# A change to a kernel

A Trainium2 kernel in Tile. Each change is traced through the code before it is run; then its result is given, and at the end why.

## The inputs

From the reference program:

~~~python
D_MODEL = 1024
BATCH = 1
SEQ = 512
DEPTH = 2
HEAD_DIM = 64
CONV_CH = 256
CONV_K = 31
SC_CH = 256
SC_K = 3
SWA_Q_HEADS = 4
SWA_KV_HEADS = 2
WINDOW = 128
BLOCK = 128
FOX_HEADS = 4
N_BUCKETS = 32
MAX_DISTANCE = 128
D_FF = 2816
N_BRANCH = 4
EPS = 1e-6
NEG_INF = -1e30
SWA_COLS = (SWA_Q_HEADS + 2 * SWA_KV_HEADS) * HEAD_DIM
FOX_COLS = 3 * FOX_HEADS * HEAD_DIM + FOX_HEADS
_SIZES = (CONV_CH, CONV_CH,
          SC_CH, SC_CH, SC_CH,
          SWA_Q_HEADS * HEAD_DIM, SWA_KV_HEADS * HEAD_DIM, SWA_KV_HEADS * HEAD_DIM,
          FOX_HEADS * HEAD_DIM, FOX_HEADS * HEAD_DIM, FOX_HEADS * HEAD_DIM, FOX_HEADS,
          N_BRANCH * D_MODEL)
SPLITS = tuple(int(s) for s in np.cumsum(_SIZES)[:-1])
IN_COLS = int(sum(_SIZES))
kernel_name = "hybrid_gated_conformer_shortconv_swa_fox"
_drawn_inputs = setup_inputs
def setup_inputs(seed: int = 0) -> dict:
    key = jax.random.key(seed)
    ks = jax.random.split(key, 32)
    L, D = DEPTH, D_MODEL
    return {
        "x": _normal(ks[0], (BATCH, SEQ, D), 1.0),
        "rel_bias": _normal(ks[1], (N_BUCKETS, SWA_Q_HEADS), 0.5),
        "ffn1_norm": 1.0 + _normal(ks[2], (L, D), 0.05),
        "ffn1_w_gate": _normal(ks[3], (L, D, D_FF), D ** -0.5),
        "ffn1_w_up": _normal(ks[4], (L, D, D_FF), D ** -0.5),
        "ffn1_w_down": _normal(ks[5], (L, D_FF, D), D_FF ** -0.5),
        "mix_norm": 1.0 + _normal(ks[6], (L, D), 0.05),
        "w_in": _normal(ks[7], (L, D, IN_COLS), D ** -0.5),
        "b_forget": 3.0 + _normal(ks[8], (L, FOX_HEADS), 0.5),
        "conf_dw": _normal(ks[9], (L, CONV_K, CONV_CH), CONV_K ** -0.5),
        "conf_dw_b": _normal(ks[10], (L, CONV_CH), 0.02),
        "conf_ln_g": 1.0 + _normal(ks[11], (L, CONV_CH), 0.05),
        "conf_ln_b": _normal(ks[12], (L, CONV_CH), 0.02),
        "conf_w_out": _normal(ks[13], (L, CONV_CH, D), CONV_CH ** -0.5),
        "sc_conv": _normal(ks[14], (L, SC_K, SC_CH), SC_K ** -0.5),
        "sc_w_out": _normal(ks[15], (L, SC_CH, D), SC_CH ** -0.5),
        "swa_q_norm": 1.0 + _normal(ks[16], (L, HEAD_DIM), 0.05),
        "swa_k_norm": 1.0 + _normal(ks[17], (L, HEAD_DIM), 0.05),
        "swa_sink": _normal(ks[18], (L, SWA_Q_HEADS), 0.5),
        "swa_w_o": _normal(ks[19], (L, SWA_Q_HEADS * HEAD_DIM, D), (SWA_Q_HEADS * HEAD_DIM) ** -0.5),
        "fox_q_norm": 1.0 + _normal(ks[20], (L, HEAD_DIM), 0.05),
        "fox_k_norm": 1.0 + _normal(ks[21], (L, HEAD_DIM), 0.05),
        "fox_w_o": _normal(ks[22], (L, FOX_HEADS * HEAD_DIM, D), (FOX_HEADS * HEAD_DIM) ** -0.5),
        "w_out": _normal(ks[23], (L, D, D), D ** -0.5),
        "ffn2_norm": 1.0 + _normal(ks[24], (L, D), 0.05),
        "ffn2_w_gate": _normal(ks[25], (L, D, D_FF), D ** -0.5),
        "ffn2_w_up": _normal(ks[26], (L, D, D_FF), D ** -0.5),
        "ffn2_w_down": _normal(ks[27], (L, D_FF, D), D_FF ** -0.5),
    }
def setup_inputs(seed=0):
    import zlib
    import numpy as np
    out = dict(_drawn_inputs(seed))
    spreads = {}
    factors = {'conf_dw_b': 3.4,
     'conf_ln_b': 7.088,
     'swa_q_norm': 8.0,
     'swa_k_norm': 8.0,
     'swa_sink': 29.626,
     'fox_q_norm': 6.609,
     'fox_k_norm': 5.872}
    for name, (base, spread) in spreads.items():
        noise = np.random.default_rng([zlib.crc32(name.encode()), seed]).standard_normal(out[name].shape)
        drawn = base * np.exp(spread * noise) if base else spread * noise
        out[name] = __import__('jax').numpy.asarray(drawn.astype(out[name].dtype))
    for name, factor in factors.items():
        out[name] = (out[name] * factor).astype(out[name].dtype)
    return out
~~~

## The kernel

This version passes the check below. Parts that the changes do not touch are left out, as marked.

~~~python
from collections import deque
from contextlib import ExitStack
import numpy as np
import concourse.bass as bass
from concourse import mybir
F32 = mybir.dt.float32
F32R = mybir.dt.float32r
BF16 = mybir.dt.bfloat16
AF = mybir.ActivationFunctionType
ALU = mybir.AluOpType
AX = mybir.AxisListType
P = 128
S = 512
NB = 4
D = 1024
KD = 8
FF = 2816
NF = 22
HALVES = ((0, 12), (12, 22))
EPS = 1e-6
NEG = -1e30
O_N1, O_NM, O_N2 = 0, 8, 16
O_DW = 24
O_DWB = O_DW + 62
O_LNG = O_DWB + 2
O_LNB = O_LNG + 2
O_SC = O_LNB + 2
O_AQ = O_SC + 6
O_AK, O_FQ, O_FK = O_AQ + 1, O_AQ + 2, O_AQ + 3
O_SK = O_AK + 3
O_BF = O_SK + 4
# ... lines 32 to 46 stand in the diff
    sb = ctx.enter_context(tc.tile_pool(name="sb", bufs=1))
    psp = ctx.enter_context(tc.tile_pool(name="ps", bufs=1, space=bass.MemoryType.PSUM))
    uid = [0]
    def T(shape, dt, tag, bufs=1):
        uid[0] += 1
        return sb.tile(shape, dt, tag=tag, bufs=bufs, name=f"{tag}_{uid[0]}")
    def PSM():
        uid[0] += 1
        return psp.tile([P, S], F32, tag="mm", bufs=6, name=f"mm_{uid[0]}")
    def PSB():
        uid[0] += 1
        return psp.tile([P, S], F32, tag="bg", bufs=2, name=f"bg_{uid[0]}")
    def TP():
        return T([P, S], F32, "tp", 5)
    def SM(n):
        return T([P, n], F32, f"sm{n}", 6)
    def LT(i, dt=F32R):
        return T([P, S], dt, f"L{i}")
    def f(ap):
        return ap.bitcast(F32)
    V, A = nc.vector, nc.scalar
    mm = nc.tensor.matmul
    def stt(o, i0, s, i1, a, b):
        V.scalar_tensor_tensor(out=o, in0=i0, scalar=s, in1=i1, op0=a, op1=b)
    def ts(o, i0, s1, s2, a, b=None):
        if b is None:
            V.tensor_scalar(out=o, in0=i0, scalar1=s1, scalar2=None, op0=a)
        else:
            V.tensor_scalar(out=o, in0=i0, scalar1=s1, scalar2=s2, op0=a, op1=b)
# ... lines 76 to 87 stand in the diff
    def cm(i):
        return ct[:, C_M + i:C_M + i + 1]
    def pc(l, o, n=1):
        return pt_[:, l * NPAR + o:l * NPAR + o + n]
    nchunk = wst.shape[0]
# ... lines 93 to 100 stand in the diff
            sched.append(("w", ci))
            ci += 1
        for kc in range(4):
            sched.append(("v", l * 4 + kc))
        for _ in range(n_mix_tail + per_ffn):
            sched.append(("w", ci))
            ci += 1
    assert ci == nchunk
    loaded = deque()
# ... lines 110 to 117 stand in the diff
        src = wst[i] if kind == "w" else wv[i]
        st = T([P, n], F32, "ws", 2)
# ... lines 120 to 128 stand in the diff
        return loaded.popleft()
    def kt(w, c=P):
        return [t.rearrange("p (k c) -> p k c", c=c) for t in w]
    def mm3(ps, w, xx, first, last):
        mm(ps, lhsT=w[0], rhs=xx[0], start=first, stop=False)
        mm(ps, lhsT=w[0], rhs=xx[1], start=False, stop=False)
        mm(ps, lhsT=w[1], rhs=xx[0], start=False, stop=last)
# ... lines 136 to 164 stand in the diff
        else:
# ... lines 166 to 178 stand in the diff
    def proj2(st, wa, pa, wb, pb):
        for k in range(KD):
            for w, ps in ((wa, pa), (wb, pb)):
                mm3(ps, (w[0][:, k, :], w[1][:, k, :]), st.x[k], k == 0, k == KD - 1)
    def down(hs, mg, nk, after):
        pss = [PSM() for _ in range(4)]
        for kc in range(nk):
            w = kt(nextw(), S)
            for c in range(4):
                for kk in range(2):
                    mm3(pss[c], (w[0][:, kk, c * P:(c + 1) * P], w[1][:, kk, c * P:(c + 1) * P]),
# ... lines 190 to 196 stand in the diff
                wg, wu = kt(nextw()), kt(nextw())
# ... lines 198 to 203 stand in the diff
                gs, us = TP(), TP()
                V.tensor_mul(gs, pg, st.rb)
                A.activation(gs, gs, AF.Silu)
                V.tensor_mul(us, pu, st.rb)
                V.tensor_mul(us, us, gs)
                i = 2 * (t - t0)
                h, hl = LT(i), LT(i + 1)
                split(h, hl, us)
                hs.append((h, hl))
            last = hi_ == 1
# ... lines 214 to 224 stand in the diff
    def setup():
        V.tensor_copy(idb, ident)
        V.tensor_copy(cmb, ct[:, C_CM:C_CM + P])
        rt = T([32, 4], F32, "rt")
        nc.gpsimd.dma_start(rt, relb)
        oh = TP()
        nc.gpsimd.dma_start(oh[0:32, 0:384], cst[0:32, C_OH:C_OH + 384])
        ng = TP()
        nc.gpsimd.dma_start(ng[0:4, 0:384], cst[0:4, C_NEG:C_NEG + 384])
        ps = PSB()
        mm(ps[0:4, 0:384], lhsT=rt, rhs=oh[0:32, 0:384], start=True, stop=True)
        br = TP()
        V.tensor_add(br[0:4, 0:384], ps[0:4, 0:384], ng[0:4, 0:384])
        scr = tc.dram_tile([4, P * 385], F32, name="toep")
        dst = bass.AP(tensor=scr.tensor, offset=scr.offset, ap=[[P * 385, 4], [385, P], [1, 384]])
        nc.gpsimd.dma_start(dst, br[0:4, 0:384].rearrange("p (o c) -> p o c", o=1).to_broadcast([4, P, 384]))
# ... lines 241 to 247 stand in the diff
                q.popleft()()
                n -= 1
        cacc = [None, None]
        uu = [None, None]
        def conv_taps(c, j0, j1):
            def go():
                if cacc[c] is None:
                    cacc[c] = T([P, S], F32, f"cacc{c}")
                for j in range(j0, j1):
# ... lines 257 to 263 stand in the diff
        def glu(c, pa, pb):
            sg, ca = TP(), TP()
            V.tensor_mul(sg, pb, rb)
            A.activation(sg, sg, AF.Sigmoid)
            V.tensor_mul(ca, pa, rb)
            u = T([P, 30 + S], F32, f"u{c}")
# ... lines 270 to 277 stand in the diff
            def mean():
                s["a"] = TP()
                V.tensor_add(s["a"], cacc[0], cacc[1])
                ps = PSB()
                mm(ps, lhsT=ones, rhs=s["a"], start=True, stop=True)
                for c in range(2):
                    stt(cacc[c], ps, -4.0, cacc[c], ALU.mult, ALU.add)
            def var():
                q0, q1 = TP(), TP()
                A.activation(q0, cacc[0], AF.Square, scale=2.0)
                A.activation(q1, cacc[1], AF.Square, scale=2.0)
                V.tensor_add(q0, q0, q1)
# ... lines 290 to 296 stand in the diff
                    V.tensor_mul(y, cacc[c], s["r"])
                    ts(y, y, pc(l, O_LNG + c), pc(l, O_LNB + c), ALU.mult, ALU.add)
                    A.activation(sg, y, AF.Sigmoid)
                    V.tensor_mul(y, y, sg)
                    hi, lo = LT(20 + 2 * c), LT(21 + 2 * c)
                    split(hi, lo, y)
# ... lines 303 to 364 stand in the diff
            ab, e, w, t = SM(16), SM(16), SM(16), SM(16)
            ts(ab, z, -1.0, None, ALU.mult)
            V.tensor_tensor(out=ab, in0=ab, in1=z, op=ALU.min)
            A.activation(e, ab, AF.Exp)
            ts(w, e, 1.0, None, ALU.add)
            A.activation(t, w, AF.Ln)
            stt(e, w, -1.0, e, ALU.add, ALU.subtract)
            V.reciprocal(w, w)
            V.tensor_mul(e, e, w)
            V.tensor_sub(t, t, e)
            stt(t, z, 0.0, t, ALU.min, ALU.subtract)
            lg = T([P, NB, 4, 32], F32, "L25")
            V.memset(lg, 0.0)
            t3 = t.rearrange("p (j h o) -> p j h o", j=NB, o=1)
            for c in range(4):
                ts(lg[:, :, :, c:c + 1], t3, 1.0 if c < 2 else -1.0, None, ALU.mult)
            ps = PSB()
            for j in range(NB):
                mm(ps[:, j * P:], lhsT=lg[:, j].rearrange("p h c -> p (h c)"), rhs=tri[:, 0:S - j * P],
                   start=j == 0, stop=j == NB - 1)
            hi, lo = LT(24), TP()
            A.copy(hi, ps)
            V.tensor_sub(lo, ps, f(hi))
            for o, m in ((bq, 0), (bk, 3)):
                t = TP()
                ts(t, lo, cm(m + 1), cm(m + 2), ALU.mult, ALU.add)
                stt(o, f(hi), cm(m), t, ALU.mult, ALU.add)
        fo = [(None, None), (None, None)]
        ptile = {}
        def fox_unit(h, i):
            def go():
                t, r = h // 2, slice(64 * (h % 2), 64 * (h % 2) + 64)
                if i == 0:
                    ptile["h"] = T([P, 2048], F32R, "pth").rearrange("p (q j c) -> p q j c", q=4, j=4)
                    ptile["l"] = T([P, 2048], F32R, "ptl").rearrange("p (q j c) -> p q j c", q=4, j=4)
                    V.memset(f(ptile["h"][:, 2, 3, :]), 0.0)
                    V.memset(f(ptile["l"][:, 2, 3, :]), 0.0)
                W = (i + 1) * P
                N = max(W, 256)
                qs_, hb = slice(i * P, (i + 1) * P), slice(32 * h, 32 * h + 4)
                ps = PSB()
                (qh, ql), (kh, kl) = fq[t], fk[t]
                mm(ps[:, 0:N], lhsT=qh[r, qs_], rhs=kh[r, 0:N], start=True, stop=False)
                mm(ps[:, qs_], lhsT=idb, rhs=cmb, start=False, stop=False)
                mm(ps[:, 0:N], lhsT=qh[r, qs_], rhs=kl[r, 0:N], start=False, stop=False)
                mm(ps[:, 0:N], lhsT=ql[r, qs_], rhs=kh[r, 0:N], start=False, stop=False)
                mm(ps[:, 0:N], lhsT=bq[hb, qs_], rhs=bk[hb, 0:N], start=False, stop=True,
                   tile_position=(32 * h, 0))
                nm, sm = SM(1), SM(1)
                V.tensor_reduce(nm, ps[:, 0:W], AX.X, ALU.max, negate=True)
                p = TP()
                A.activation(p[:, 0:W], ps[:, 0:W], AF.Exp, bias=nm, accum_out=sm)
                V.reciprocal(sm, sm)
                ts(p[:, 0:W], p[:, 0:W], sm, None, ALU.mult)
                pT = PSB()
                for j in range(i + 1):
                    nc.tensor.transpose(pT[:, j * P:(j + 1) * P], p[:, j * P:(j + 1) * P], ident)
                split(ptile["h"][:, i, 0:i + 1, :].rearrange("p j c -> p (j c)"),
                      ptile["l"][:, i, 0:i + 1, :].rearrange("p j c -> p (j c)"), pT[:, 0:W])
            return go
        def fox_out(h):
            def go():
                t, r = h // 2, slice(64 * (h % 2), 64 * (h % 2) + 64)
                if h % 2 == 0:
                    fo[t] = (LT(16 + 2 * t), LT(17 + 2 * t))
                ps = PSB()
                for j in range(NB):
                    q0 = min(j, 2)
                    v0, v1 = (z[:, j, P + t * P:P + (t + 1) * P] for z in (vh, vl))
                    p0, p1 = ptile["h"][:, q0:, j, :], ptile["l"][:, q0:, j, :]
                    o = ps[:, q0 * P:]
                    mm(o, lhsT=v0, rhs=p0, start=j == 0, stop=False)
                    mm(o, lhsT=v0, rhs=p1, start=False, stop=False)
                    mm(o, lhsT=v1, rhs=p0, start=False, stop=j == NB - 1)
                split(fo[t][0][r, :], fo[t][1][r, :], ps[r, :])
            return go
        aq, ak = [], [None]
        so = [(None, None), (None, None)]
        stile = {}
        def swa_unit(pr, n):
            def go():
                if n == 0:
                    stile["h"] = T([P, 2048], F32R, "pth").rearrange("p (h s c) -> p h s c", h=2, s=8)
                    stile["l"] = T([P, 2048], F32R, "ptl").rearrange("p (h s c) -> p h s c", h=2, s=8)
# ... lines 449 to 452 left out
                qs_ = slice(n * P, (n + 1) * P)
                c0 = max(n - 1, 0) * P
                (qh, ql), (kh, kl) = aq[pr], ak[0]
                s = TP().rearrange("p (h k) -> p h k", h=2)
                for hf in range(2):
                    r = slice(64 * hf, 64 * hf + 64)
                    ps = PSB()
                    mm3(ps[:, 0:256], (qh[r, qs_], ql[r, qs_]), (kh[r, c0:c0 + 256], kl[r, c0:c0 + 256]),
                        True, True)
                    V.tensor_add(s[:, hf, 0:W], ps[:, 0:W], bias[:, 2 * pr + hf, 256 - W:256])
                mx, es, sm = SM(2), SM(2), SM(2)
                sk = pc(l, O_SK + 2 * pr, 2)
# ... lines 465 to 467 left out
                A.activation(es, es, AF.Exp)
                ts(mx, mx, -1.0, None, ALU.mult)
                for hf in range(2):
                    A.activation(s[:, hf, 0:W], s[:, hf, 0:W], AF.Exp, bias=mx[:, hf:hf + 1],
# ... lines 472 to 474 left out
                pT = PSB()
                for hf in range(2):
                    ts(s[:, hf, 0:W], s[:, hf, 0:W], sm[:, hf:hf + 1], None, ALU.mult)
                    for b in range(nb):
                        nc.tensor.transpose(pT[:, hf * W + b * P:hf * W + (b + 1) * P],
                                            s[:, hf, b * P:(b + 1) * P], ident)
                sl = (slice(0, 1), slice(1, 3), slice(3, 5), slice(5, 8, 2))[n]
                split(stile["h"][:, :, sl, :], stile["l"][:, :, sl, :],
                      pT[:, 0:2 * W].rearrange("p (h b c) -> p h b c", h=2, b=nb))
            return go
        def swa_out(pr):
            def go():
                so[pr] = (LT(26 + 2 * pr), LT(27 + 2 * pr))
                for hf in range(2):
                    r = slice(64 * hf, 64 * hf + 64)
                    ps = PSB()
                    for n_, j in enumerate((0, 2, 1, 3)):
                        q0 = min(j, 2) * P
                        v0, v1 = vh[:, j, 0:P], vl[:, j, 0:P]
                        p0 = stile["h"][:, hf, 2 * j:2 * j + 2, :]
                        p1 = stile["l"][:, hf, 2 * j:2 * j + 2, :]
                        o = ps[:, q0:q0 + 256]
                        mm(o, lhsT=v0, rhs=p0, start=n_ == 0, stop=False, skip_group_check=True)
                        mm(o, lhsT=v0, rhs=p1, start=False, stop=False, skip_group_check=True)
# ... lines 499 to 551 stand in the diff
        def branch(ops, kind, work):
            for mg in range(2):
                wo = kt(nextw(), S)
                for c in range(4):
                    d = 4 * mg + c
                    w, pg, pp = kt(nextw()), PSM(), PSM()
                    proj(st, w, pg)
                    for kk in range(2):
                        mm3(pp, (wo[0][:, kk, c * P:(c + 1) * P], wo[1][:, kk, c * P:(c + 1) * P]),
                            ops[kk], kk == 0, kk == 1)
                    sg = TP()
                    V.tensor_mul(sg, pg, rb)
                    A.activation(sg, sg, AF.Sigmoid)
                    if kind == 0:
                        mg_[d] = LT(d, F32)
                        V.tensor_mul(mg_[d], pp, sg)
                    else:
                        V.tensor_mul(sg, pp, sg)
                        V.tensor_add(mg_[d], mg_[d], sg)
                    if kind == 3:
                        hi, lo = LT(mslots[d]), LT(mslots[d] + 1)
                        split(hi, lo, mg_[d])
                        mT.append((hi, lo))
# ... lines 575 to 588 stand in the diff
        pump(qf, 99)
# ... lines 590 to 614 stand in the diff
def _buckets():
    d = np.arange(P)
    big = 16 + (np.log(np.maximum(d, 1).astype(np.float32) / np.float32(16))
                / np.float32(np.log(8.0)) * np.float32(16)).astype(np.int32)
    return np.where(d < 16, d, np.minimum(big, 31))
def _constants():
    c = np.zeros((P, NCST), np.float32)
# ... lines 622 to 627 stand in the diff
    c[:, C_CM:C_CM + P] = np.where(p[None] <= p[:, None], 0.0, NEG)
    r = p % 32
# ... lines 630 to 635 stand in the diff
        if 0 <= dist < P:
            c[b[dist], C_OH + e] = 1.0
        else:
            c[:, C_NEG + e] = NEG
    return c
def _tiles_k8(w):
    n = w.shape[1] // P
    return w.reshape(KD, P, n, P).transpose(2, 1, 0, 3).reshape(n, P, 1024)
def _tiles_k2(w):
    kc = w.shape[0] // 256
    return w.reshape(kc, 2, P, 2, S).transpose(3, 0, 2, 1, 4).reshape(2, kc, P, 1024)
def _arrays(i):
    chunks, vals = [], []
    def ffn(l, n):
        g, u = _tiles_k8(i[f"ffn{n}_w_gate"][l]), _tiles_k8(i[f"ffn{n}_w_up"][l])
        d = _tiles_k2(i[f"ffn{n}_w_down"][l])
        for t0, t1 in HALVES:
            for t in range(t0, t1):
                chunks.extend([g[t], u[t]])
            for mg in range(2):
                chunks.extend(d[mg, t0 // 2:t1 // 2])
    par = []
    rep = lambda a: np.broadcast_to(a[None], (P, a.shape[0]))
    col = lambda a: np.tile(a, 2)[:, None]
    for l in range(2):
# ... lines 661 to 670 stand in the diff
        so = i["swa_w_o"][l].reshape(4, 64, D)[[0, 2, 1, 3]].reshape(256, D)
        for b, wo in ((1, i["sc_w_out"][l]), (2, so), (0, i["conf_w_out"][l]), (3, i["fox_w_o"][l])):
            o = _tiles_k2(wo)
            for mg in range(2):
                chunks.append(o[mg, 0])
                chunks.extend(gates[b * 8 + 4 * mg:b * 8 + 4 * mg + 4])
        o = _tiles_k2(i["w_out"][l])
        for mg in range(2):
            chunks.extend(o[mg])
        ffn(l, 2)
        par += [i["ffn1_norm"][l].reshape(KD, P).T, i["mix_norm"][l].reshape(KD, P).T,
                i["ffn2_norm"][l].reshape(KD, P).T]
        par += [i["conf_dw"][l][:, c * P:(c + 1) * P].T for c in range(2)]
        par += [i[n][l].reshape(2, P).T for n in ("conf_dw_b", "conf_ln_g", "conf_ln_b")]
        par += [i["sc_conv"][l][:, c * P:(c + 1) * P].T for c in range(2)]
        par += [col(i[n][l]) for n in ("swa_q_norm", "swa_k_norm", "fox_q_norm", "fox_k_norm")]
        par += [rep(i["swa_sink"][l][[0, 2, 1, 3]]), rep(i["b_forget"][l])]
    return {
        "xin": i["x"][0].T.reshape(KD, P, S).transpose(1, 0, 2),
        "wst": np.stack(chunks),
        "wv": np.concatenate(vals),
        "par": np.concatenate(par, axis=1),
        "relb": i["rel_bias"][:, [0, 2, 1, 3]],
        "cst": _constants(),
    }
def kernel(**inputs):
# ... lines 697 to 701 left out
    for name, a in _arrays({k: np.asarray(v) for k, v in inputs.items()}).items():
        a = np.ascontiguousarray(a)
        arrays[name] = a
        args.append(nc.dram_tensor(name, a.shape, mybir.dt.from_np(a.dtype), kind="ExternalInput").ap())
    args.append(nc.dram_tensor("out", (P, KD, S), F32, kind="ExternalOutput").ap())
# ... lines 707 to 710 left out
    return np.ascontiguousarray(got.transpose(1, 0, 2).reshape(D, S).T)[None]
~~~

## The check

Each version is built for the chip and then run in the instruction-level simulator with its race detector on. The run must end, and the outputs must be finite and agree with the reference within bounds. A version can fail by a data race, a semaphore race, a deadlock, NaN or inf, wrong values, a read of memory that it has not written, or a refusal by the build. The simulator fills memory that was never written with NaN and refuses most reads of bytes that still belong to an earlier tile. Tile gives a tile its slot at its first write; tiles of one tag take their slots in the order in which the code first writes them, while other ready work may be reordered; a deadlock over slots is found when the kernel is built. The race detector takes semaphore waits and drains, with what follows from them, as order. Queue order serves between TensorE's matmuls and transposes, except in the row-tile case below; on another engine it does not order a compute instruction's write after an earlier compute instruction's read, whatever the distance. It also counts as data races, when nothing orders them, two engines on one PSUM bank and 32-partition quadrant, reads included; two matmuls from different row tiles of one tiling mode into one bank and quadrant; and two Pool instructions in which different Q7 cores both read or both write the same 16 partitions, the cores being counted from each operand's start partition. A wait on an engine's compute instruction covers its earlier compute instructions. Most reads of SBUF or PSUM bytes last written under another tensor's name are refused, padding included.

## Change 1, to the kernel above

~~~diff
--- before.py
+++ after.py
@@ -32,15 +32,19 @@
 NPAR = O_BF + 4
 C_ONE = 0
 C_BD = 128
-C_ID = 256
-C_TRI = 384
-C_CM = 896
-C_M = 1024
-C_EPS = 1030
-C_OH = 1031
+C_BQ = 256
+C_ID = 384
+C_TRI = 512
+C_CM = 1024
+C_M = 1152
+C_EPS = 1158
+C_EPS64 = 1159
+C_OH = 1160
 C_NEG = C_OH + 384
 NCST = C_NEG + 384
 SWA_PAIRS = ((0, 2), (1, 3))
+ZORDER = ("ca0", "cb0", "ca1", "cb1", "aq0", "sc0", "aq1", "sx0", "ak", "sb0", "V",
+          "fq0", "sc1", "fq1", "sx1", "fk0", "sb1", "fk1")
 def _trunk(tc, xin, wst, wv, par, relb, cst, out):
     nc = tc.nc
     ctx = ExitStack()
@@ -76,12 +80,11 @@
     x = [T([P, S], F32, f"x{k}") for k in range(KD)]
     pt_ = T([P, 2 * NPAR], F32, "par")
     ct = T([P, C_OH], F32, "cst")
-    A.dma_start(pt_, par)
-    for k in range(KD):
-        A.dma_start(x[k], xin[:, k, :])
-    nc.gpsimd.dma_start(ct, cst[:, 0:C_OH])
+    nc.sync.dma_start(pt_, par)
+    eps64 = ct[:, C_EPS64:C_EPS64 + 1]
     ones = ct[:, C_ONE:C_ONE + P]
     bd = ct[:, C_BD:C_BD + P]
+    bq1 = ct[:, C_BQ:C_BQ + P]
     ident = ct[:, C_ID:C_ID + P]
     tri = ct[:, C_TRI:C_TRI + S]
     eps = ct[:, C_EPS:C_EPS + 1]
@@ -93,8 +96,8 @@
     sched = []
     ci = 0
     per_ffn = 2 * NF + 2 * (NF // 2)
-    n_mix_head = 8
-    n_mix_tail = 9 + 4 * (2 + 8) + 8
+    n_mix_head = ZORDER.index("V")
+    n_mix_tail = len(ZORDER) - 1 - n_mix_head + 4 * (2 + 8) + 8
     for l in range(2):
         n1 = per_ffn + n_mix_head
         for _ in range(n1):
@@ -110,8 +113,6 @@
     pos = [0]
     AHEAD = 2
     def load_one():
-        if pos[0] >= len(sched):
-            return
         kind, i = sched[pos[0]]
         pos[0] += 1
         n = 1024 if kind == "w" else 776
@@ -120,9 +121,29 @@
         wh = T([P, n], F32R, "wh", 3)
         wl = T([P, n], F32R, "wl", 3)
         nc.sync.dma_start(st, src)
-        A.copy(wh, st)
-        V.tensor_sub(wl, st, f(wh))
+        split(wh, wl, st)
         loaded.append((wh, wl))
+    def load_first():
+        ts_ = []
+        for i in range(2):
+            pos[0] += 1
+            ts_.append((T([P, 1024], F32, "ws", 2), T([P, 1024], F32R, "wh", 3), T([P, 1024], F32R, "wl", 3)))
+        nc.sync.dma_start(x[0], xin[:, 0, :])
+        for h in range(2):
+            sl = slice(512 * h, 512 * h + 512)
+            for i in range(2):
+                nc.sync.dma_start(ts_[i][0][:, sl], wst[i, :, sl])
+            for k in (1, 2, 3) if h == 0 else (4, 5, 6, 7):
+                nc.sync.dma_start(x[k], xin[:, k, :])
+        nc.sync.dma_start(ct, cst[:, 0:C_OH])
+        norm_split(st, 0)
+        for h in range(2):
+            sl = slice(512 * h, 512 * h + 512)
+            for t in ts_:
+                split(t[1][:, sl], t[2][:, sl], t[0][:, sl])
+            for k in (1, 2, 3) if h == 0 else (4, 5, 6, 7):
+                norm_split(st, k)
+        loaded.extend(t[1:] for t in ts_)
     def nextw():
         while len(loaded) <= AHEAD and pos[0] < len(sched):
             load_one()
@@ -136,29 +157,28 @@
     def split(o_hi, o_lo, src):
         A.copy(o_hi, src)
         V.tensor_sub(o_lo, src, f(o_hi))
-    def newton(r, r0, v, t, vscale=None):
-        stt(t, r0, -0.5, r0, ALU.mult, ALU.mult)
-        stt(t, v, eps, t, ALU.add, ALU.mult)
-        stt(r, t, 1.5, r0, ALU.add, ALU.mult)
-    def rstd(r, v, t, r0):
-        A.activation(r0, v, AF.Ln, bias=eps)
+    def rstd(r, v, r0, e=None):
+        e = eps if e is None else e
+        A.activation(r0, v, AF.Ln, bias=e)
         A.activation(r0, r0, AF.Exp, scale=-0.5)
-        newton(r, r0, v, t)
+        stt(r, r0, -0.5, r0, ALU.mult, ALU.mult)
+        stt(r, v, e, r, ALU.add, ALU.mult)
+        stt(r, r, 1.5, r0, ALU.add, ALU.mult)
     class Norm:
         pass
     def norm_begin(l, off):
         st = Norm()
-        st.l, st.off, st.hi, st.lo = l, off, [], []
+        st.l, st.off, st.x = l, off, []
         st.ss = None
         return st
-    def norm_tile(st, k):
+    def norm_split(st, k):
         g = pc(st.l, st.off + k)
         hi = T([P, S], F32R, f"xh{k}")
         lo = T([P, S], F32R, f"xl{k}")
         A.activation(hi, x[k], AF.Identity, scale=g)
         stt(lo, x[k], g, f(hi), ALU.mult, ALU.subtract)
-        st.hi.append(hi)
-        st.lo.append(lo)
+        st.x.append((hi, lo))
+    def norm_sq(st, k):
         if st.ss is None:
             st.ss = T([P, S], F32, "ss")
             A.activation(st.ss, x[k], AF.Square)
@@ -166,13 +186,13 @@
             sq = TP()
             A.activation(sq, x[k], AF.Square)
             V.tensor_add(st.ss, st.ss, sq)
-    def norm_end(st):
+    def norm_end(st, k0):
+        for k in range(k0, KD):
+            norm_sq(st, k)
         ps = PSB()
         mm(ps, lhsT=ones, rhs=st.ss, start=True, stop=True)
-        rb = T([P, S], F32, "rb")
-        rstd(rb, ps, TP(), TP())
-        st.rb = rb
-        st.x = list(zip(st.hi, st.lo))
+        st.rb = T([P, S], F32, "rb")
+        rstd(st.rb, ps, TP())
     def proj(st, w, ps):
         for k in range(KD):
             mm3(ps, (w[0][:, k, :], w[1][:, k, :]), st.x[k], k == 0, k == KD - 1)
@@ -190,7 +210,7 @@
                         hs[2 * kc + kk], kc == 0 and kk == 0, kc == nk - 1 and kk == 1)
                 if kc == nk - 1:
                     after(4 * mg + c, pss[c])
-    def ffn(st, nxt, fin=None):
+    def ffn(st, nxt, fin=None, mid=True):
         for hi_, (t0, t1) in enumerate(HALVES):
             hs = []
             for t in range(t0, t1):
@@ -198,6 +218,9 @@
                 pg, pu = PSM(), PSM()
                 if t == 0:
                     proj2(st, wg, pg, wu, pu)
+                    norm_end(st, 4 if mid else 0)
+                    if not mid:
+                        setup()
                 else:
                     proj(st, wg, pg)
                     proj(st, wu, pu)
@@ -214,11 +237,14 @@
             def after(d, ps):
                 stt(x[d], ps, 0.5, x[d], ALU.mult, ALU.add)
                 if last and nxt is not None:
-                    norm_tile(nxt, d)
+                    norm_split(nxt, d)
                 if last and fin is not None:
                     fin(d)
             for mg in range(2):
                 down(hs, mg, (t1 - t0) // 2, after)
+                if last and nxt is not None and mg == 0:
+                    for d in range(4):
+                        norm_sq(nxt, d)
     idb = T([P, P], BF16, "idb")
     cmb = T([P, P], BF16, "cmb")
     bias = T([P, 4, 256], F32, "bias")
@@ -241,7 +267,6 @@
         src = bass.AP(tensor=scr.tensor, offset=scr.offset + 127, ap=[[384, P], [P * 385, 4], [1, 256]])
         nc.gpsimd.dma_start(bias, src)
     def mixer(l, st, nxt):
-        rb = st.rb
         qa, qs, qf = deque(), deque(), deque()
         def pump(q, n):
             while n > 0 and q:
@@ -257,7 +282,7 @@
                     w = pc(l, O_DW + c * 31 + j)
                     src = uu[c][:, j:j + S]
                     if j == 0:
-                        ts(cacc[c], src, w, pc(l, O_DWB + c), ALU.mult, ALU.add)
+                        A.activation(cacc[c], src, AF.Identity, bias=pc(l, O_DWB + c), scale=w)
                     else:
                         stt(cacc[c], src, w, cacc[c], ALU.mult, ALU.add)
             return go
@@ -270,8 +295,8 @@
             uu[c] = u
             V.memset(u[:, 0:30], 0.0)
             V.tensor_mul(u[:, 30:30 + S], ca, sg)
-            for j in range(0, 31, 2):
-                qa.append(conv_taps(c, j, min(31, j + 2)))
+            for j in range(31):
+                qa.append(conv_taps(c, j, j + 1))
         confT = []
         def layernorm():
             s = {}
@@ -290,7 +315,7 @@
                 ps = PSB()
                 mm(ps, lhsT=ones, rhs=q0, start=True, stop=True)
                 s["r"] = TP()
-                rstd(s["r"], ps, TP(), TP())
+                rstd(s["r"], ps, TP())
             def act(c):
                 def go():
                     y, sg = TP(), TP()
@@ -303,62 +328,17 @@
                     confT.append((hi, lo))
                 return go
             qa.extend([mean, var, act(0), act(1)])
-        def qknorm(ps, g, scale, li):
+        def qknorm(ps, off, isq, li):
             z, sq = TP(), TP()
             V.tensor_mul(z, ps, rb)
             A.activation(sq, z, AF.Square)
             pb = PSB()
-            mm(pb, lhsT=bd, rhs=sq, start=True, stop=True)
-            r = TP()
-            rstd(r, pb, sq, TP())
-            if scale != 1.0:
-                ts(z, z, g, scale, ALU.mult, ALU.mult)
-                V.tensor_mul(z, z, r)
-            else:
-                stt(z, z, g, r, ALU.mult, ALU.mult)
+            mm(pb, lhsT=bq1 if isq else bd, rhs=sq, start=True, stop=True)
+            rstd(sq, pb, TP(), eps64 if isq else eps)
+            stt(z, z, pc(l, off), sq, ALU.mult, ALU.mult)
             hi, lo = LT(li), LT(li + 1)
             split(hi, lo, z)
             return hi, lo
-        for c in range(2):
-            wa, wb = kt(nextw()), kt(nextw())
-            pa, pb = PSM(), PSM()
-            if c == 0:
-                proj2(st, wa, pa, wb, pb)
-                ps = PSB()
-                for j in range(NB):
-                    mm(ps[:, j:j + 1], lhsT=st.ss[:, j * P:(j + 1) * P], rhs=ones[:, 0:1],
-                       start=True, stop=True)
-                rc = T([P, NB], F32, "rc")
-                rstd(rc, ps[:, 0:NB], SM(4), SM(4))
-            else:
-                proj(st, wa, pa)
-                proj(st, wb, pb)
-            glu(c, pa, pb)
-            pump(qa, 1)
-        fq, fk = [], []
-        for dst, off, scale, base in ((fq, O_FQ, 0.125, 8), (fk, O_FK, 1.0, 12)):
-            for t in range(2):
-                w, ps = kt(nextw()), PSM()
-                proj(st, w, ps)
-                dst.append(qknorm(ps, pc(l, off), scale, base + 2 * t))
-                pump(qa, 1)
-        pv = [PSM() for _ in range(NB)]
-        for kc in range(4):
-            w = kt(nextw(), 388)
-            for j in range(NB):
-                for kk in range(2):
-                    xh, xl = st.x[2 * kc + kk]
-                    sl = slice(j * P, (j + 1) * P)
-                    mm3(pv[j][:, 0:388], (xh[:, sl], xl[:, sl]), (w[0][:, kk, :], w[1][:, kk, :]),
-                        kc == 0 and kk == 0, kc == 3 and kk == 1)
-            pump(qa, 1)
-        vh, vl = T([P, NB, 384], F32R, "vh"), T([P, NB, 384], F32R, "vl")
-        fl = T([P, NB, 4], F32, "fl")
-        for j in range(NB):
-            vv = TP()
-            ts(vv[:, 0:388], pv[j][:, 0:388], rc[:, j:j + 1], None, ALU.mult)
-            split(vh[:, j, :], vl[:, j, :], vv[:, 0:384])
-            V.tensor_add(fl[:, j, :], vv[:, 384:388], pc(l, O_BF, 4))
         bq, bk = T([P, S], F32R, "bq"), T([P, S], F32R, "bk")
         def forget():
             z = fl.rearrange("p j h -> p (j h)")
@@ -499,53 +479,93 @@
                         mm(o, lhsT=v1, rhs=p0, start=False, stop=n_ >= 2, skip_group_check=True)
                     split(so[pr][0][r, :], so[pr][1][r, :], ps[r, :])
             return go
-        forget()
-        for pr in range(2):
+        zp = {}
+        fq, fk = [None] * 2, [None] * 2
+        scT = []
+        vh, vl = T([P, NB, 384], F32R, "vh"), T([P, NB, 384], F32R, "vl")
+        fl = T([P, NB, 4], F32, "fl")
+        rc = T([P, NB], F32, "rc")
+        def values():
+            pv = [PSM() for _ in range(NB)]
+            for kc in range(4):
+                w = kt(nextw(), 388)
+                for j in range(NB):
+                    sl = slice(j * P, (j + 1) * P)
+                    for kk in range(2):
+                        xh, xl = st.x[2 * kc + kk]
+                        mm3(pv[j][:, 0:388], (xh[:, sl], xl[:, sl]), (w[0][:, kk, :], w[1][:, kk, :]),
+                            kc == 0 and kk == 0, kc == 3 and kk == 1)
+                pump(qa, 2)
+                pump(qs, 1)
+            for j in range(NB):
+                c = rc[:, j:j + 1]
+                A.activation(vh[:, j, :], pv[j][:, 0:384], AF.Identity, scale=c)
+                stt(vl[:, j, :], pv[j][:, 0:384], c, f(vh[:, j, :]), ALU.mult, ALU.subtract)
+                stt(fl[:, j, :], pv[j][:, 384:388], c, pc(l, O_BF, 4), ALU.mult, ALU.add)
+            forget()
+        def evacuate(z, ps):
+            c = int(z[-1]) if z[-1].isdigit() else 0
+            if z in ("ca0", "ca1"):
+                zp[z] = ps
+            elif z in ("cb0", "cb1"):
+                glu(c, zp[f"ca{c}"], ps)
+            elif z in ("aq0", "aq1"):
+                aq.append(qknorm(ps, O_AQ, True, 16 + 2 * c))
+            elif z == "ak":
+                ak[0] = qknorm(ps, O_AK, False, 20)
+            elif z in ("fq0", "fq1"):
+                fq[c] = qknorm(ps, O_FQ, True, 8 + 2 * c)
+            elif z in ("fk0", "fk1"):
+                fk[c] = qknorm(ps, O_FK, False, 12 + 2 * c)
+            elif z in ("sc0", "sc1"):
+                su = T([P, 2 + S], F32, "su")
+                zp["su"] = su
+                V.memset(su[:, 0:2], 0.0)
+                V.tensor_mul(su[:, 2:2 + S], ps, rb)
+            elif z in ("sx0", "sx1"):
+                su, t = zp["su"], TP()
+                V.tensor_mul(t, ps, rb)
+                V.tensor_mul(su[:, 2:2 + S], su[:, 2:2 + S], t)
+            else:
+                su, t, b = zp["su"], TP(), TP()
+                V.tensor_mul(b, ps, rb)
+                A.activation(t, su[:, 0:S], AF.Identity, scale=pc(l, O_SC + 3 * c))
+                for j in (1, 2):
+                    stt(t, su[:, j:j + S], pc(l, O_SC + 3 * c + j), t, ALU.mult, ALU.add)
+                V.tensor_mul(t, t, b)
+                hi, lo = LT(22 + 2 * c), LT(23 + 2 * c)
+                split(hi, lo, t)
+                scT.append((hi, lo))
+        wa, wb = kt(nextw()), kt(nextw())
+        pa, pb_ = PSM(), PSM()
+        proj2(st, wa, pa, wb, pb_)
+        norm_end(st, 4)
+        rb = st.rb
+        pr_ = PSB()
+        for j in range(NB):
+            mm(pr_[:, j:j + 1], lhsT=st.ss[:, j * P:(j + 1) * P], rhs=ones[:, 0:1], start=True, stop=True)
+        rstd(rc, pr_[:, 0:NB], SM(4))
+        evacuate("ca0", pa)
+        evacuate("cb0", pb_)
+        for z in ZORDER[2:]:
+            if z == "V":
+                values()
+                for h in range(4):
+                    for i in range(NB):
+                        qf.append(fox_unit(h, i))
+                    qf.append(fox_out(h))
+                continue
             w, ps = kt(nextw()), PSM()
             proj(st, w, ps)
-            aq.append(qknorm(ps, pc(l, O_AQ), 0.125, 16 + 2 * pr))
-            pump(qa, 1)
-        w, ps = kt(nextw()), PSM()
-        proj(st, w, ps)
-        ak[0] = qknorm(ps, pc(l, O_AK), 1.0, 20)
-        for pr in range(2):
-            for n in range(NB):
-                qs.append(swa_unit(pr, n))
-            qs.append(swa_out(pr))
-        for h in range(4):
-            for i in range(NB):
-                qf.append(fox_unit(h, i))
-            qf.append(fox_out(h))
-        pump(qa, 1)
-        scT = []
-        for c in range(2):
-            w, ps = kt(nextw()), PSM()
-            proj(st, w, ps)
-            sc = TP()
-            V.tensor_mul(sc, ps, rb)
-            pump(qa, 1)
-            pump(qs, 1)
-            w, ps = kt(nextw()), PSM()
-            proj(st, w, ps)
-            sx = TP()
-            V.tensor_mul(sx, ps, rb)
-            su = T([P, 2 + S], F32, "su", 1)
-            V.memset(su[:, 0:2], 0.0)
-            V.tensor_mul(su[:, 2:2 + S], sc, sx)
-            ts(sc, su[:, 0:S], pc(l, O_SC + 3 * c), None, ALU.mult)
-            for j in (1, 2):
-                stt(sc, su[:, j:j + S], pc(l, O_SC + 3 * c + j), sc, ALU.mult, ALU.add)
-            pump(qa, 1)
-            pump(qs, 1)
-            w, ps = kt(nextw()), PSM()
-            proj(st, w, ps)
-            V.tensor_mul(sx, ps, rb)
-            V.tensor_mul(sc, sc, sx)
-            hi, lo = LT(22 + 2 * c), LT(23 + 2 * c)
-            split(hi, lo, sc)
-            scT.append((hi, lo))
-            pump(qa, 1)
-            pump(qs, 1)
+            evacuate(z, ps)
+            if z == "ak":
+                for pr in range(2):
+                    for n in range(NB):
+                        qs.append(swa_unit(pr, n))
+                    qs.append(swa_out(pr))
+            pump(qa, 2 if z[0] != "f" else 1)
+            if z != "ak":
+                pump(qs, 1)
         mg_ = [None] * KD
         mT = []
         mslots = (8, 10, 12, 14, 20, 24, 26, 28)
@@ -575,14 +595,14 @@
                     work()
         def w0():
             pump(qa, 2)
-            pump(qs, 1)
-        def w1():
-            pump(qa, 1)
-            pump(qf, 1)
+            pump(qs if qs else qf, 1)
         branch(scT, 0, w0)
         pump(qs, 99)
         pump(qa, 99)
         layernorm()
+        def w1():
+            pump(qa, 1)
+            pump(qf, 1)
         branch(so, 1, w1)
         pump(qa, 99)
         branch(confT, 2, lambda: pump(qf, 2))
@@ -590,25 +610,22 @@
         branch(fo, 3, lambda: None)
         def after(d, ps):
             V.tensor_add(x[d], ps, x[d])
-            norm_tile(nxt, d)
+            norm_split(nxt, d)
         for mg in range(2):
             down(mT, mg, 4, after)
+            if mg == 0:
+                for d in range(4):
+                    norm_sq(nxt, d)
     st = norm_begin(0, O_N1)
-    for k in range(KD):
-        norm_tile(st, k)
-    norm_end(st)
-    setup()
+    load_first()
     for l in range(2):
         sm_ = norm_begin(l, O_NM)
-        ffn(st, sm_)
-        norm_end(sm_)
+        ffn(st, sm_, mid=l > 0)
         s2 = norm_begin(l, O_N2)
         mixer(l, sm_, s2)
-        norm_end(s2)
         if l == 0:
             st = norm_begin(1, O_N1)
             ffn(s2, st)
-            norm_end(st)
         else:
             ffn(s2, None, lambda d: nc.sync.dma_start(out[:, d, :], x[d]))
     ctx.close()
@@ -622,6 +639,7 @@
     p = np.arange(P)
     c[:, C_ONE:C_ONE + P] = 1.0 / D
     c[:, C_BD:C_BD + P] = (p[:, None] // 64 == p[None] // 64) / 64.0
+    c[:, C_BQ:C_BQ + P] = p[:, None] // 64 == p[None] // 64
     c[:, C_ID:C_ID + P] = np.eye(P)
     c[:, C_TRI:C_TRI + P] = p[:, None] <= p[None]
     c[:, C_TRI + P:C_TRI + S] = 1.0
@@ -630,6 +648,7 @@
     for i, m in enumerate((r == 0, r == 1, (r == 2) | (r == 3), r == 2, r == 3, (r == 0) | (r == 1))):
         c[:, C_M + i] = m
     c[:, C_EPS] = EPS
+    c[:, C_EPS64] = 64 * EPS
     b = _buckets()
     for e in range(384):
         dist = 255 - e
@@ -661,10 +680,12 @@
         w = i["w_in"][l]
         ffn(l, 1)
         sl = lambda a, n=P: np.arange(a, a + n)
-        head = [sl(0), sl(256), sl(128), sl(384), sl(1792), sl(1920), sl(2048), sl(2176)]
-        tail = [np.concatenate([sl(1280 + 64 * a, 64), sl(1280 + 64 * b, 64)]) for a, b in SWA_PAIRS]
-        tail += [sl(1536), sl(768), sl(1024), sl(512), sl(896), sl(1152), sl(640)]
-        chunks.extend(_tiles_k8(w[:, np.concatenate(head + tail)]))
+        cols = {"ak": sl(1536)}
+        for c in range(2):
+            for z, o in (("ca", 0), ("cb", 256), ("sb", 512), ("sc", 768), ("sx", 1024), ("fq", 1792), ("fk", 2048)):
+                cols[f"{z}{c}"] = sl(o + P * c)
+            cols[f"aq{c}"] = np.concatenate([sl(1280 + 64 * h, 64) for h in SWA_PAIRS[c]])
+        chunks.extend(_tiles_k8(w[:, np.concatenate([cols[z] for z in ZORDER if z != "V"])]))
         wv = w[:, np.concatenate([sl(1664), sl(2304, 256), sl(2560, 4)])]
         vals.append(wv.reshape(4, 2, P, 388).transpose(0, 2, 1, 3).reshape(4, P, 776))
         gates = _tiles_k8(w[:, 2564:])
~~~

### Trace

1. Hunk by hunk.
 - Constants: `C_BQ` is inserted at 256 and later offsets move; `C_EPS64` = 1159 and `C_OH` = 1160; `ZORDER` is new.
 - Initial loads move to the sync queue; `eps64` and `bq1` are new views of `ct`.
 - `n_mix_head` and `n_mix_tail` come from `ZORDER`.
 - `load_one` uses `split`; `load_first` fills the first two weight chunks by halves (tags ws, wh, wl).
 - `rstd` loses one scratch tile. `norm_tile` becomes `norm_split` and `norm_sq`; `norm_end` takes `k0`.
 - `ffn` calls `norm_end` after `proj2`, and `setup()` when `mid` is false.
 - Conv tap 0 moves to ScalarE; `qa` holds one tap per entry.
 - `qknorm` takes `isq`. The projection order becomes a loop over `ZORDER` with `values()` and `evacuate()`; the q/k/v code and the `pump` calls move.
 - The tail calls `norm_sq`; the host packs constants and columns to match.

2. Constants. `C_BD` 128..255, `C_BQ` 256..383, `C_ID` 384..511, `C_TRI` 512..1023, `C_CM` 1024..1151, `C_M` 1152..1157, `C_EPS` 1158, `C_EPS64` 1159, `C_OH` 1160. Nothing overlaps. `ct` is `[P, C_OH]`, and its DMA brings `cst[:, 0:C_OH]`, so `bq1` and `eps64` are loaded. It grows by 129 floats, 516 bytes per partition; this is small.

3. Schedule counts. `ZORDER.index("V")` is 10 and the list has 18 names, so the head is 10 and the tail begins with 7. The old code had 8 and 9: the sum is 17 both times. The host concatenates `ZORDER` without "V", 17 chunks, so `assert ci == nchunk` holds and the columns follow the same list. `aq0` takes `SWA_PAIRS[0]`, as before.

4. `load_first`. Can it read anything before its DMA? `norm_split(st, 0)` reads `x[0]` and `pt_`, both already sent to DMA in the code, and Tile orders them. Both halves of `ws` are written, then both halves of `wh` and `wl`. `st` there is the outer name, assigned before the call. `pos` becomes 2 and `loaded` holds two pairs. The first `nextw()` sees length 2 and loads the third chunk; the second loads the fourth, which waits for a wh slot until `proj2` has read chunk 0. `proj2` needs only chunks 0 and 1 and the x splits, so no cycle arises.

5. Norms. In the first ffn, `norm_end(st, 0)` squares k = 0..7. Elsewhere four are squared after `mg == 0` and four in `norm_end(st, 4)`; `st.ss` is created once at k = 0. `st.rb` is written by `norm_end` before `V.tensor_mul(gs, pg, st.rb)`, which follows in the code. In the mixer `rb = st.rb` follows `norm_end(st, 4)`. `glu` reads the closure `rb` only in `evacuate`, later. The xh and xl slots of `nxt` are wanted only after the last `proj` of the old norm.

6. `rstd` now writes `r` with `stt(r, r0, -0.5, r0, ...)`, then `r = (v+e)*r`, then `(r+1.5)*r0`: the same Newton step. In `qknorm`, `rstd(sq, pb, ...)` overwrites `sq` after the matmul has read it; Tile tracks that dependence. For q, `bq1` gives the sum of squares S and 64·EPS is added: 1/sqrt(S+64e) = 0.125/sqrt(S/64+e). The 0.125 factor is preserved.

7. Evacuations. `su` is written by sc0 (whole, padding by memset), multiplied by sx0, read by sb0. The next `su` is allocated at sc1, after sb0. `pa` of ca1 stays in one of the six mm banks until cb1. `values()` takes four. The order fits.

8. Now the queue `qs` against `values()`. It is filled when `z == "ak"`: `for n in range(NB): qs.append(swa_unit(pr, n))`, then `qs.append(swa_out(pr))`. Entries are 0..3 = units (0,0)..(0,3), entry 4 = `swa_out(0)`, entries 5..8 the units of pair 1, entry 9 = `swa_out(1)`. Does any entry need `vh` or `vl`? `swa_out` has `v0, v1 = vh[:, j, 0:P], vl[:, j, 0:P]` and gives them to `mm(o, lhsT=v0, ...)`. In the old code the V projection came wholly before `qs` was filled. In the new code "V" comes after "ak" and "sb0".

9. Pops by hand in layer 0. At "ak", the guard `if z != "ak"` stops the pump, so 10 entries remain. At "sb0", `pump(qs, 1)` runs unit (0,0). At "V", `values()` begins; its loop over `kc` ends each trip with `pump(qs, 1)`:
 - kc = 0: unit (0,1).
 - kc = 1: unit (0,2).
 - kc = 2: unit (0,3).
 - kc = 3: entry 4, `swa_out(0)`.
 The only writers of `vh` and `vl` are `A.activation(vh[:, j, :], ...)` and `stt(vl[:, j, :], ...)`, and they stand in `for j in range(NB)` after the kc loop.

10. Could something rescue the order? `pump` pops and calls at once (`q.popleft()()`), so `swa_out(0)` is traced there. The names are bound, because `vh, vl = T(...)` precedes `values`, so Python raises nothing. Tile derives dependences from the traced order: at that point no write to these tiles exists, so no read-after-write edge can arise. The later write gets at most a write-after-read edge and runs after the read. A tile gets its slot only at its first write, so layer 0's matmul reads bytes that nothing has written under these names. All four j values and both `hf` halves are affected. Layer 1 repeats this with newly created tiles.

11. Remaining places. In the rest of `values()`, `forget()` reads `fl` after its writes. `qf` is filled after `values()`, so every fox unit follows `bq`, `bk` and the `vh` writes; `fk1`, needed by h = 2, precedes the branches that pump `qf`. `w0` takes `qf` only once `qs` is empty. Conv tap 0 as Identity with `[P,1]` scale and bias is legal on ScalarE, which computes func(scale·in + bias), as the Trainium skill's page "ScalarE: Activation LUTs" states. `layernorm()` is queued after `pump(qa, 99)`. The `vh` activation and the `stt` reads of `pv` take one PSUM tensor each, within the VectorE limit.

12. Weighing. The surrounding rewrite checks out; one fault is certain and independent of timing: on kc = 3 of layer 0, `swa_out(0)` feeds TensorE with `vh` and `vl` before their first write. The forecast is a refused read of unwritten memory. NaN from that fill, or an earlier complaint by the build about a tile with no slot, are less likely labels for the same fault.

Verdict before the run: it reads memory that it has not written, or goes out of bounds (chance of passing: 3 in 100).

### Result

The version read memory that it had not written, or went out of bounds.

~~~text
RuntimeError: Attempt to read data for sbuf tensor vh_420_2504 (id: 363) accessed memory that's uninitialized
~~~

## Trying a fix

Step 10 found this fault: `vh_420_2504` is the `vh` tile that `swa_out(0)` hands to `mm` as `lhsT`. Step 9 counts that entry as the pop of trip kc = 3, ahead of the `A.activation(vh[:, j, :], ...)` writes in `values()`.

~~~diff
--- before.py
+++ after.py
@@ -497,5 +497,6 @@
                             kc == 0 and kk == 0, kc == 3 and kk == 1)
                 pump(qa, 2)
-                pump(qs, 1)
+                if kc < 3:
+                    pump(qs, 1)
             for j in range(NB):
                 c = rc[:, j:j + 1]
~~~

Now sb0 and the first three trips pop the four units of pair 0, and `swa_out(0)` follows fq0, after `vh` and `vl` are written. The other five entries go at sc1, fq1, sx1, fk0 and sb1, so the queue is empty before any fox entry takes `pth`. No slot is added. The remaining risk is a second fault in this wide rewrite that the refused read hid, such as a race or a slot cycle. Chance of passing: 85 in 100.

The patched version passed the check.

The run confirms that no later fault stood behind the refused read; the patched version was not run on a chip. The guard cures the fault: trip `kc` = 3 pops nothing from `qs`, and `swa_out(0)` is traced after "fq0". It gives up the swa work between that last trip and the `for j` loop. The order still rests on a count of pops; withholding `swa_out(0)` and the entries behind it from `qs` until `values()` has run would remove that, untested. The entries behind it must wait too, because `swa_unit(1, 0)` puts new tiles in `stile`, which `swa_out(0)` reads.

## Why change 1 failed

The check refuses a read of memory that the version has not written, and the message reports one. Tile makes a read wait only for writes already traced, so a write that stands later in the code cannot supply it. Before the change, V was projected and split before `qs` was filled, so any pop of `swa_out` came after the writes.

By the code's order a chip would be harmed too: the matmul would take whatever SBUF held in place of V (not run).

The trace in hindsight. The forecast was right, by the right cause. Steps 8 to 10 decided it and hold: the count in step 9 puts the early read on the last trip. The result settles step 12's alternatives: it was an uninitialized read, neither NaN nor a complaint by the build about a slot. Step 10's remark on layer 1 was not seen on its own, since the failing run stopped first. Steps 2 to 7 and 11 find no fault, and the patched version keeps those parts and passes.

To carry over. When work queued as closures is pumped from a new place, count the pops up to each call and check that every tile the popped closure reads is written earlier in traced order, since Tile can order a read only after writes already traced.
